# Two-layer trunk: Winograd-style feed-forward blocks with linear and attention mixers

A Trainium2 kernel in Tile, and a series of changes to it. Each change is traced through the code, then its result is given.

`trunk` walks one list, `stream`, of weight blocks; `block` hands them out in order and `feed` prepares them up to `LOOKAHEAD` = 4 blocks ahead. Each block is split by ScalarE and VectorE into `hi` and `lo` tiles of `wpool`, and `mm3` multiplies them in three TensorE matmuls that accumulate in PSUM. Plain blocks arrive by DMA in a `w` tile; the "P" blocks of the seven-product scheme are built from `raw` tiles, which `load`, `form` and `sums` take from the `gpool` of the current `ffn`, `RAW_BUFS` = 10 slots in all. `load` runs ahead of use by `LEAD` (8 for `P1`, 5 for `P2`, 9 otherwise), and `ends[0]` marks where the current `ffn` stops in `stream`. Slots, data dependencies and the order of first writes within a tag order the engines.

## The inputs

The reference program's inputs, by name, type and shape:

~~~text
x: float32 [1, 256, 1024]
l0_ffn1_norm: float32 [1024]
l0_ffn1_w_up: float32 [1024, 5632]
l0_ffn1_w_down: float32 [2816, 1024]
l0_mix_norm: float32 [1024]
l0_w_in: float32 [1024, 3592]
l0_conv_w: float32 [4, 1536]
l0_a_log: float32 [4]
l0_dt_bias: float32 [4]
l0_gdn_norm: float32 [128]
l0_w_out: float32 [1024, 1024]
l0_ffn2_norm: float32 [1024]
l0_ffn2_w_up: float32 [1024, 5632]
l0_ffn2_w_down: float32 [2816, 1024]
l1_ffn1_norm: float32 [1024]
l1_ffn1_w_up: float32 [1024, 5632]
l1_ffn1_w_down: float32 [2816, 1024]
l1_mix_norm: float32 [1024]
l1_w_in: float32 [1024, 3072]
l1_lambda_q1: float32 [64]
l1_lambda_k1: float32 [64]
l1_lambda_q2: float32 [64]
l1_lambda_k2: float32 [64]
l1_diff_norm: float32 [128]
l1_w_out: float32 [1024, 1024]
l1_ffn2_norm: float32 [1024]
l1_ffn2_w_up: float32 [1024, 5632]
l1_ffn2_w_down: float32 [2816, 1024]
final_norm: float32 [1024]
~~~

## The kernel

This version passes the check below. Parts that the changes do not touch are left out, as marked.

~~~python
import math
from contextlib import ExitStack
import numpy as np
import concourse.bacc as bacc
import concourse.bass as bass
import concourse.tile as tile
from concourse import mybir
from concourse._compat import with_exitstack
from concourse.bass_utils import run_bass_kernel_spmd
F32 = mybir.dt.float32
F32R = mybir.dt.float32r
AF = mybir.ActivationFunctionType
ALU = mybir.AluOpType
AX = mybir.AxisListType
PSUM = bass.MemoryType.PSUM
P = 128
D = 1024
S = 256
NT = S // P
KD = D // P
FF = 2816
KF = FF // P
H = 4
EPS = 1e-6
CW = 512
BLK = 1024
SMALL_PAD, PAD0, PAD1 = 96, 56, 88
W_BUFS = 5
S_BUFS = 5
LOOKAHEAD = 4
LEAD, RAW_BUFS = {"P1": 8, "P2": 5}, 10
GDN_STEPS, RET_STEPS, GDN_LAG = 2, 3, 2
LAMBDA_INIT = 0.8 - 0.6 * math.exp(-0.3)
BIG = 1.0e30
TRIPLE = ((1, "gate"), (3, "up"), (4, "last"))
MATE, LAST = 2, 5
LEVELS = (1, 2, 4, 8, 16, 32, 64)
@with_exitstack
def trunk(ctx, tc, a, out):
    nc = tc.nc
    consts = ctx.enter_context(tc.tile_pool(name="consts", bufs=1))
    consts.tile([P, 96], F32, name="pad0")
    wpool = ctx.enter_context(tc.tile_pool(name="wpool", bufs=3))
    work = ctx.enter_context(tc.tile_pool(name="work", bufs=2))
    small = ctx.enter_context(tc.tile_pool(name="small", bufs=2))
    small.tile([P, SMALL_PAD], F32, name="pad2", bufs=1)
    psA = ctx.enter_context(tc.tile_pool(name="psA", bufs=4, space=PSUM))
    psB = ctx.enter_context(tc.tile_pool(name="psB", bufs=2, space=PSUM))
    psT = ctx.enter_context(tc.tile_pool(name="psT", bufs=2, space=PSUM))
    def pA(name):
        return psA.tile([P, CW], F32, tag="acc", name=name)
    def pB(name):
        return psB.tile([P, CW], F32, tag="mx", name=name)
    def pT(name):
        return psT.tile([P, CW], F32, tag="tr", name=name)
    def cut(runs):
        r = []
        for k0, nk, n, cols in runs:
            kb = min(nk, BLK // n)
            for k in range(k0, k0 + nk, kb):
                kk = min(kb, k0 + nk - k)
                at, pieces = 0, []
                for w, c, m in cols:
                    pieces.append((at, m, w[k * P:(k + kk) * P, c:c + m].rearrange("(k p) c -> p k c", p=P)))
                    at += m
                r.append((kk, n, pieces))
        return r
    SEVEN = ("P1", "M0", "P6", "M1", "P5", "M2", "P3", "P7", "M3", "P2", "P4")
    DOWN = ("H0", "H1", "P1", "H2", "P6", "H3", "P5", "H4", "P3", "P7", "H5", "P2", "P4", "H6")
    def one(w, k0, nk, c, n=CW):
        return (k0, nk, n, [(w, c, n)])
    def seven(w, cols, n, order, **between):
        kb = BLK // n
        def quarter(i, j, p):
            r0 = (4 * i + kb * p) * P
            return w[r0:r0 + kb * P, cols[j]:cols[j] + n].rearrange("(k p) c -> p k c", p=P)
        st = {}
        r = []
        for x in order:
            if x[0] == "P":
                r += [(x, p, st, quarter, n) for p in range(4 // kb)]
            else:
                r.append(between[x[0]][int(x[1])])
        return r
    def up_runs(w, first=False):
        mates = {"gate": [one(w, 0, 8, MATE * CW)], "up": [one(w, 0, 8, FF + MATE * CW)],
                 "last": [(0, 8, CW, [(w, LAST * CW, 256), (w, FF + LAST * CW, 256)])]}
        r = cut(([one(w, 0, 1, 0), one(w, 1, 1, 0), one(w, 2, 6, 0)] if first else [one(w, 0, 8, 0)])
                + [one(w, 0, 8, FF)])
        for c, mate in TRIPLE:
            r += seven(w, (c * CW, FF + c * CW), CW, SEVEN, M=cut(mates[mate]))
        return r
    def down_runs(w):
        return seven(w, (0, CW), CW, DOWN, H=cut([one(w, 8, KF - 8, 0)])) + cut([one(w, 8, KF - 8, CW)])
    def in0_runs(w):
        r = [one(w, 0, 8, 512), one(w, 0, 8, 0), one(w, 0, 8, 2048, 264), one(w, 0, 8, 1024),
             one(w, 0, 8, 2312, 256)]
        return r + [one(w, 0, 8, c) for c in (2568, 3080, 1536)]
    def in1_runs(w):
        r = [one(w, k0, 4, c * CW) for k0 in (0, 4) for c in (3, 4)]
        return r + [one(w, 0, 8, c * CW) for c in (5, 0, 1, 2)]
    def out_runs(w, first):
        return [one(w, k0, 4, c * CW) for k0 in (first, 4 - first) for c in (0, 1)]
    stream, ends = [], []
    for l, w_in, w_out, in_runs, out_first in ((0, a["l0_w_in"], a["l0_w_out"], in0_runs, 4),
                                               (1, a["l1_w_in"], a["l1_w_out"], in1_runs, 4)):
        for f in (1, 2):
            stream += up_runs(a[f"l{l}_ffn{f}_w_up"], not stream) + down_runs(a[f"l{l}_ffn{f}_w_down"])
            ends.append(len(stream))
            if f == 1:
                stream += cut(in_runs(w_in) + out_runs(w_out, out_first))
    ready = []
    pos = [0, 0]
    spool = [None]
    loaded = [0]
    def load(x, p, st, quarter, n):
        def raw(nm):
            if nm not in st:
                st[nm] = spool[0].tile([P, BLK], F32, tag="raw", name="raw", bufs=RAW_BUFS)
            return st[nm]
        for nm, *src in {"P1": (("a", (0, 0)),), "P6": (("t", (0, 1), (0, 0)), ("d", (1, 1))),
                         "P7": (("b", (0, 1), (1, 1)),), "P2": (("c", (1, 0)),)}.get(x, ()):
            v = raw(nm + str(p)).rearrange("p (k n) -> p k n", n=n)
            nc.sync.dma_start(out=v, in_=quarter(*src[0], p))
            if src[1:]:
                nc.gpsimd.dma_start(out=v, in_=quarter(*src[1], p), accum_op=ALU.add)
    def form(x, p, st):
        def new():
            return spool[0].tile([P, BLK], F32, tag="raw", name="raw", bufs=RAW_BUFS)
        g = {k[0]: v for k, v in st.items() if k[1] == str(p)}
        if x == "P6":
            st[f"u{p}"] = g["u"] = new()
            nc.vector.tensor_tensor(out=g["u"], in0=g["t"], in1=g["d"], op=ALU.add)
        return g[{"P1": "a", "P6": "u", "P7": "b", "P5": "t", "P2": "c", "P4": "u", "P3": "d"}[x]]
    def feed():
        i = pos[1]
        pos[1] += 1
        hi = wpool.tile([P, BLK], F32R, tag="hi", name=f"hi{i}", bufs=S_BUFS)
        lo = wpool.tile([P, BLK], F32R, tag="lo", name=f"lo{i}", bufs=S_BUFS)
        w = None
        if not isinstance(stream[i][0], str):
            k, n, pieces = stream[i]
            w = wpool.tile([P, BLK], F32, tag="w", name=f"w{i}", bufs=W_BUFS)
            wv = w[:, :k * n].rearrange("p (k n) -> p k n", n=n)
            for at, m, src in pieces:
                nc.sync.dma_start(out=wv[:, :, at:at + m], in_=src)
        some = 0
        while loaded[0] < len(stream) and loaded[0] <= i + LEAD.get(stream[loaded[0]][0], 9):
            if isinstance(stream[loaded[0]][0], str):
                if spool[0] is None or loaded[0] >= ends[0] or some == 2:
                    break
                some += 1
                load(*stream[loaded[0]])
            loaded[0] += 1
        if w is None:
            n = stream[i][4]
            k = BLK // n
            w = form(*stream[i][:3])
        nc.scalar.copy(out=hi[:, :k * n], in_=w[:, :k * n])
        nc.vector.tensor_tensor(out=lo[:, :k * n], in0=w[:, :k * n], in1=hi[:, :k * n].bitcast(F32), op=ALU.subtract)
        if stream[i][0] == "P6":
            nc.gpsimd.dma_start(out=w.rearrange("p (k n) -> p k n", n=n), in_=stream[i][3](1, 0, stream[i][1]),
                                accum_op=ALU.add)
        ready.append((k, hi[:, :k * n].rearrange("p (k n) -> p k n", n=n),
                      lo[:, :k * n].rearrange("p (k n) -> p k n", n=n)))
    def block():
        while pos[1] < len(stream) and pos[1] <= pos[0] + LOOKAHEAD:
            feed()
        pos[0] += 1
        return ready.pop(0)
    tasks = []
    speed = {}
    def spawn(g, steps=1):
        tasks.append(g)
        speed[g] = steps
        return g
    def tick():
        for g in list(tasks):
            for _ in range(speed[g]):
                if g in tasks and next(g, "end") == "end":
                    tasks.remove(g)
    def finish(g):
        while g in tasks:
            tick()
    x_sb = consts.tile([P, NT, D], F32, name="x_sb")
    ident = consts.tile([P, P], F32, name="ident")
    norms = consts.tile([P, 6, KD], F32, name="norms")
# ... lines 188 to 196 left out
    ones = consts.tile([P, P], F32, name="ones")
    nc.gpsimd.memset(ones, 1.0)
    mhalf = consts.tile([P, 16], F32, name="mhalf")
    consts.tile([P, 64], F32, name="pad1")
    nc.gpsimd.memset(mhalf, -0.5)
    xT_hi = consts.tile([P, KD, S], F32R, name="xT_hi")
    xT_lo = consts.tile([P, KD, S], F32R, name="xT_lo")
    def split(hi, lo, src, scale=None):
        if scale is None:
            nc.scalar.copy(out=hi, in_=src)
            nc.vector.tensor_tensor(out=lo, in0=src, in1=hi.bitcast(F32), op=ALU.subtract)
        else:
            nc.scalar.activation(out=hi, in_=src, func=AF.Identity, scale=scale)
            nc.vector.scalar_tensor_tensor(out=lo, in0=src, scalar=scale, in1=hi.bitcast(F32),
                                           op0=ALU.mult, op1=ALU.subtract)
    def rsqrt(dst, src, scale, n):
        v = small.tile([P, 16], F32, tag="rsq", name="rsq")
        nc.vector.tensor_scalar(out=v[:, :n], in0=src, scalar1=scale, scalar2=EPS, op0=ALU.mult, op1=ALU.add)
        nc.gpsimd.tensor_tensor(out=dst, in0=v[:, :n], in1=mhalf[:, :n], op=ALU.pow)
    class Norm:
        pass
    def new_norm(idx):
        n = Norm()
        n.idx = idx
        n.ss = small.tile([P, 2, NT], F32, tag="ss", name=f"ss{idx}")
        n.rstd = small.tile([P, NT], F32, tag="rstd", name=f"rstd{idx}")
        return n
    def x_half_stats(n, half):
        for t in range(NT):
            sq = work.tile([P, CW], F32, tag="sq", name="sq")
            nc.scalar.activation(out=sq, in_=x_sb[:, t, half * CW:(half + 1) * CW], func=AF.Square,
                                 accum_out=n.ss[:, half, t:t + 1])
        if half == 1:
            tot = small.tile([P, NT], F32, tag="tot", name="tot")
            nc.vector.tensor_tensor(out=tot, in0=n.ss[:, 0, :], in1=n.ss[:, 1, :], op=ALU.add)
            rsqrt(n.rstd, tot, 1.0 / D, NT)
    def x_half_transpose(n, half):
        for kp in range(2):
            ps = pT("xtr")
            for j in range(2):
                k = half * 4 + kp * 2 + j
                for t in range(NT):
                    nc.tensor.transpose(ps[:, j * S + t * P: j * S + (t + 1) * P],
                                        x_sb[:, t, k * P:(k + 1) * P], ident)
            for j in range(2):
                k = half * 4 + kp * 2 + j
                split(xT_hi[:, k, :], xT_lo[:, k, :], ps[:, j * S:(j + 1) * S], norms[:, n.idx, k:k + 1])
    def mm3(ps, xh, xl, wh, wl, start, stop, more=False):
        nc.tensor.matmul(ps, lhsT=xh, rhs=wh, start=start, stop=False, skip_group_check=more)
        nc.tensor.matmul(ps, lhsT=xh, rhs=wl, start=False, stop=False, skip_group_check=more)
        nc.tensor.matmul(ps, lhsT=xl, rhs=wh, start=False, stop=stop, skip_group_check=more)
    def xs_run(pss, hi, lo, k0, nk, kmin=0, kmax=KD - 1, t_major=False):
        k = k0
        while k < k0 + nk:
            kk, wh, wl = block()
            parts = [(k + i, wh[:, i, :], wl[:, i, :]) for i in range(kk)]
            k += kk
            if t_major and k + 4 > k0 + nk:
                while k < k0 + nk:
                    kk, wh, wl = block()
                    parts += [(k + i, wh[:, i, :], wl[:, i, :]) for i in range(kk)]
                    k += kk
            order = [(p, t) for p in parts for t in range(NT)]
            if t_major and k == k0 + nk:
                order.sort(key=lambda o: o[1])
            for (ki, whi, wli), t in order:
# ... lines 263 to 265 left out
    def residual(ps, half, scale):
        for t in range(NT):
            dst = x_sb[:, t, half * CW:(half + 1) * CW]
            nc.vector.scalar_tensor_tensor(out=dst, in0=ps[t], scalar=scale, in1=dst, op0=ALU.mult, op1=ALU.add)
    def half_done(ps, half, scale, n):
        residual(ps, half, scale)
        if n is not None:
            x_half_stats(n, half)
            yield
            x_half_transpose(n, half)
    fstate = {}
    def final(y, hf, fpool):
        cs = slice(hf * CW, (hf + 1) * CW)
        if hf == 0:
            fstate["ss"] = small.tile([P, NT, 2], F32, tag="fss", name="fss")
        ss = fstate["ss"]
        fin = fpool.tile([P, CW], F32, tag="post", name="fin", bufs=4)
        nc.gpsimd.dma_start(out=fin, in_=a["final_norm"][:, cs])
        for t in range(NT):
            xv = x_sb[:, t, cs]
            nc.vector.scalar_tensor_tensor(out=xv, in0=y[t], scalar=0.5, in1=xv, op0=ALU.mult, op1=ALU.add)
            sq = work.tile([P, CW], F32, tag="sq", name="sq")
# ... lines 288 to 291 left out
            xf = fpool.tile([P, CW], F32, tag="post", name="xf", bufs=4)
            nc.vector.tensor_tensor(out=xf, in0=xv, in1=fin, op=ALU.mult)
            tot = small.tile([P, 1], F32, tag="ftot", name="ftot")
            nc.vector.tensor_tensor(out=tot, in0=ss[:, t, 0:1], in1=ss[:, t, 1:2], op=ALU.add)
            rstd = small.tile([P, 1], F32, tag="frstd", name="frstd")
            rsqrt(rstd, tot, 1.0 / D, 1)
            o1 = work.tile([P, CW], F32, tag="og", name="o1")
            nc.vector.tensor_scalar(out=o1, in0=xf, scalar1=rstd, scalar2=None, op0=ALU.mult)
            nc.sync.dma_start(out=out[t * P:(t + 1) * P, CW:D], in_=o1)
            o0 = work.tile([P, CW], F32, tag="on", name="o0")
            nc.scalar.activation(out=o0, in_=x_sb[:, t, 0:CW], func=AF.Identity, scale=rstd)
            nc.scalar.dma_start(out=out[t * P:(t + 1) * P, 0:CW], in_=o0)
    def ffn(n, nxt):
        with tc.tile_pool(name="gpool", bufs=1) as gpool:
            gT_hi = gpool.tile([P, KF, S], F32R, name="gT_hi")
            gT_lo = gpool.tile([P, KF, S], F32R, name="gT_lo")
            forms = {}
            def sums(src_hi, src_lo):
# ... lines 310 to 312 left out
                xf = [gpool.tile([P, 4, S], F32, tag="raw", name="xf", bufs=RAW_BUFS) for _ in range(2)]
# ... lines 314 to 319 left out
                keep = gpool.tile([P, 4, P], F32, tag="post", name="keep", bufs=4)
                for nm, i0, i1, op in (("P5", q[0, 1], q[1, 1], ALU.subtract), ("P6", None, q[0, 0], ALU.subtract),
                                       ("P3", None, q[1, 0], ALU.add), ("P7", q[0, 0], q[0, 1], ALU.subtract)):
                    nc.vector.tensor_tensor(out=keep, in0=keep if i0 is None else i0, in1=i1, op=op)
                    hi = gpool.tile([P, 4, P], F32R, tag="fh" + nm, name="fh" + nm)
                    lo = gpool.tile([P, 4, P], F32R, tag="fl" + nm, name="fl" + nm)
# ... lines 326 to 328 left out
            def product(x, ps, more=False):
                hi, lo = forms[x]
                for p in range(2):
                    kk, wh, wl = block()
                    for i in range(kk):
                        mm3(ps, hi[:, 2 * p + i, :], lo[:, 2 * p + i, :], wh[:, i, :], wl[:, i, :],
                            not more and p == 0 and i == 0, p == 1 and i == kk - 1, more)
                    tick()
            def post(nm):
                return gpool.tile([P, CW], F32, tag="post", name=nm, bufs=4)
            def tt(out, in0, in1, op=ALU.add):
                nc.vector.tensor_tensor(out=out, in0=in0, in1=in1, op=op)
            def silu(src, t, width=CW, tag="og"):
                s = work.tile([P, CW], F32, tag=tag, name="s")
                nc.scalar.activation(out=s[:, :width], in_=src, func=AF.Silu, scale=n.rstd[:, t:t + 1])
                return s
            def times(src, s, t, width=CW):
                g = work.tile([P, CW], F32, tag="on", name="g")
                nc.vector.scalar_tensor_tensor(out=g[:, :width], in0=src, scalar=n.rstd[:, t:t + 1],
                                               in1=s[:, :width], op0=ALU.mult, op1=ALU.mult)
                return g
            def turn(c, gs, width):
                yield
                yield
                nk = width // P
                for t in range(NT):
                    ps = pT("gtr")
                    for j in range(nk):
                        nc.tensor.transpose(ps[:, j * P:(j + 1) * P], gs[t][:, j * P:(j + 1) * P], ident)
                    split(gT_hi[:, 4 * c:4 * c + nk, t * P:(t + 1) * P],
                          gT_lo[:, 4 * c:4 * c + nk, t * P:(t + 1) * P],
                          ps[:, :width].rearrange("p (k n) -> p k n", n=P))
            def chunk_out(c, gate, up, width):
                gs = [times(up[t], silu(gate[t], t, width), t, width) for t in range(NT)]
                next(spawn(turn(c, gs, width)))
            kept = []
            def seven_and(c, mate):
# ... lines 366 to 377 left out
                xs_run(m, xT_hi, xT_lo, 4, 2)
                product("P3", pc, True)
                u0 = post("u0")
                tt(u0, pc, q, ALU.subtract)
# ... lines 382 to 386 left out
                elif mate == "up":
                    next(spawn(turn(MATE, [times(m[t], kept.pop(0), t) for t in range(NT)], CW)))
                else:
                    chunk_out(LAST, [p[:, :256] for p in m], [p[:, 256:] for p in m], 256)
                product("P2", pa, True)
                g0 = times(u0, silu(pa, 0), 0)
                product("P4", pd, True)
                tt(q, q, pd)
                next(spawn(turn(c, [g0, times(r, silu(q, 1), 1)], CW)))
            spool[0] = gpool
            sm = spawn(sums(xT_hi, xT_lo))
            gate = [pA("gate") for _ in range(NT)]
# ... lines 399 to 405 left out
            def seven_down(y):
                sm = spawn(sums(gT_hi, gT_lo))
                k = [8]
                def rest(m):
                    xs_run(y, gT_hi, gT_lo, k[0], 2 * m, kmin=8, kmax=KF - 1)
                    k[0] += 2 * m
                def into(t, hf, v, scale):
                    dst = x_sb[:, t, hf * CW:(hf + 1) * CW]
                    nc.vector.scalar_tensor_tensor(out=dst, in0=v, scalar=scale, in1=dst, op0=ALU.mult, op1=ALU.add)
# ... lines 415 to 429 left out
                rest(1)
                product("P3", pc, True)
                into(0, 1, pc, 0.5)
                product("P7", pd)
                tt(r, r, pd, ALU.subtract)
                into(1, 1, r, 0.5)
                rest(1)
                product("P2", pa, True)
                into(0, 0, pa, 0.5)
                product("P4", pd, True)
                into(1, 0, pd, 0.5)
                rest(1)
            for hf in range(2):
                y = [pA("y"), pB("y")]
                if hf == 0:
                    seven_down(y)
                else:
                    xs_run(y, gT_hi, gT_lo, 8, KF - 8, kmin=8, kmax=KF - 1, t_major=nxt is None)
                if nxt is None:
                    final(y, hf, gpool)
                    continue
                g = spawn(half_done(y, hf, 0.5, nxt))
                next(g, None)
            spool[0] = None
            ends.pop(0)
    def out_proj(oT_hi, oT_lo, nxt, first, need):
        ys = [[pA(f"y{h}") for _ in range(NT)] for h in range(2)]
        second = 4 - first
        for k0 in (first, second):
            finish(need[k0])
            for h in range(2):
                xs_run(ys[h], oT_hi, oT_lo, k0, 4, kmin=first, kmax=second + 3)
                if k0 == second:
                    g = spawn(half_done(ys[h], h, 1.0, nxt))
                    next(g, None)
    def head_norm(o_ps, gate, scale, tag, pool):
        sq = work.tile([P, CW], F32, tag="sq", name="sq")
        nc.scalar.activation(out=sq, in_=o_ps, func=AF.Square)
        ss = small.tile([P, H], F32, tag="hss", name="hss")
        nc.vector.tensor_reduce(out=ss, in_=sq.rearrange("p (h d) -> p h d", d=P), axis=AX.X, op=ALU.add)
        rs = small.tile([P, H], F32, tag="hrs", name="hrs")
        rsqrt(rs, ss, scale, H)
        og = work.tile([P, H, P], F32, tag="og", name="og")
        if gate is not None:
            nc.vector.tensor_tensor(out=og, in0=o_ps.rearrange("p (h d) -> p h d", d=P),
                                    in1=gate.rearrange("p (h d) -> p h d", d=P), op=ALU.mult)
        else:
            nc.vector.tensor_copy(out=og, in_=o_ps.rearrange("p (h d) -> p h d", d=P))
        o = pool.tile([P, H, P], F32, tag="on" + tag, name="on")
        nc.vector.tensor_tensor(out=o, in0=og, in1=rs.unsqueeze(2).to_broadcast([P, H, P]), op=ALU.mult)
        return o
    def o_transpose(o, t, k0, oT_hi, oT_lo, scale=None):
        ps = pT("otr")
        for h in range(H):
            nc.tensor.transpose(ps[:, h * P:(h + 1) * P], o[:, h, :], ident)
        split(oT_hi[:, k0:k0 + H, t * P:(t + 1) * P], oT_lo[:, k0:k0 + H, t * P:(t + 1) * P],
              ps.rearrange("p (h n) -> p h n", n=P), scale)
    def rope(dst, ps, rstd, cos, sin, nh, dim):
        hd = dim // 2
        pv = ps.rearrange("p (h d) -> p h d", d=dim)
        b = work.tile([P, CW], F32, tag="sq", name="ropeb")
        bv = b[:, :nh * dim].rearrange("p (h d) -> p h d", d=dim)
        def mul(o, i0, i1):
            if rstd is None:
                nc.vector.tensor_tensor(out=o, in0=i0, in1=i1, op=ALU.mult)
            else:
                nc.vector.scalar_tensor_tensor(out=o, in0=i0, scalar=rstd, in1=i1, op0=ALU.mult, op1=ALU.mult)
        mul(dst, pv, cos.unsqueeze(1).to_broadcast([P, nh, dim]))
# ... lines 498 to 500 left out
    def mixer0(n, nxt):
        with tc.tile_pool(name="m0", bufs=1) as mp, tc.tile_pool(name="m0w", bufs=2) as mw:
            oT_hi = mp.tile([P, KD, S], F32R, name="oT_hi")
            oT_lo = mp.tile([P, KD, S], F32R, name="oT_lo")
            convw = mp.tile([P, 12, 4], F32, name="convw")
            nc.gpsimd.dma_start(out=convw, in_=a["convw"])
            gdnv = mp.tile([P, 9], F32, name="gdnv")
            nc.gpsimd.dma_start(out=gdnv, in_=a["gdnv"])
            SMALL0 = {nm: mp.tile([P, NT, H], F32, name=nm)
                      for nm in ("beta", "g", "gt0", "gt1", "gt2", "sp", "gcum", "kbs", "qs")}
            ea = mp.tile([P, H], F32, name="ea")
            ss = mp.tile([P, 2, NT, H], F32, name="qkss")
            rqk = mp.tile([P, 2, NT, H], F32, name="qkrs")
            ksc = mp.tile([P, H], F32, name="ksc")
            ab = mp.tile([P, NT, 8], F32, name="ab")
            mp.tile([P, PAD0], F32, name="pad")
            tri = mp.tile([P, P], F32, name="tri")
            nc.gpsimd.dma_start(out=tri, in_=a["c_tri"])
            lmask = mp.tile([P, len(LEVELS), P], F32, name="lmask")
            nc.gpsimd.dma_start(out=lmask, in_=a["c_level"])
            trineg = mp.tile([P, P], F32, name="trineg")
            nc.gpsimd.dma_start(out=trineg, in_=a["c_trineg"])
            rope64 = mp.tile([P, 2, NT, 64], F32, name="rope64")
            nc.gpsimd.dma_start(out=rope64, in_=a["c_rope64"])
            rmask = mp.tile([P, H, S], F32, name="rmask")
            nc.gpsimd.dma_start(out=rmask, in_=a["c_ret"])
            cT = [mp.tile([P, H, S], F32, tag=f"c{i}", name=f"c{i}") for i in range(3)]
            sz = mp.tile([P, NT, CW], F32, name="sz")
            srg = mp.tile([P, NT, CW], F32, name="srg")
            rv = mp.tile([P, NT, CW], F32, name="rv")
            rqT = mp.tile([P, 2, S], F32, name="rqT")
            rkT = mp.tile([P, 2, S], F32, name="rkT")
            have = set()
            def sq_tile(tag, name):
                return mp.tile([P, H, P], F32, tag=tag, name=name)
            def hv(ps):
                return ps.rearrange("p (h n) -> p h n", n=P)
            def hb(v):
                return v.unsqueeze(2).to_broadcast([P, H, P])
            def bh(m):
                return m.unsqueeze(1).to_broadcast([P, H, P])
            conv_todo = []
            def conv_in(acc, w, tag):
                yn = []
                for t in range(NT):
                    y = mp.tile([P, CW], F32, tag=f"{tag}{t}", name="yn")
                    nc.scalar.activation(out=y, in_=acc[t], func=AF.Identity, scale=n.rstd[:, t:t + 1])
                    yn.append(y)
                conv_todo.extend((w, j, yn) for j in (0, 2))
            def conv():
                done = 0
                while done < 6:
                    if conv_todo:
                        w, j0, yn = conv_todo.pop(0)
                        ps = pB("cv")
                        for j in range(2):
# ... lines 557 to 559 left out
                        for j in range(2):
                            c = 4 * w + j0 + j
                            y = ps[:, j * S:(j + 1) * S]
                            z = mw.tile([P, S], F32, tag="zc", name="zc")
# ... lines 564 to 575 left out
            def wait(*what):
                while not all(x in have for x in what):
                    yield
            def four(ps, *pairs):
                for h in range(H):
                    for i, (l, r) in enumerate(pairs):
                        nc.tensor.matmul(ps[:, h * P:(h + 1) * P], lhsT=l[:, h, :], rhs=r[:, h, :], start=i == 0,
                                         stop=i == len(pairs) - 1)
            HALVES = (slice(0, 64), slice(64, P))
            def diag(ps, l, r):
                for h in range(H):
                    for q in HALVES:
                        nc.tensor.matmul(hv(ps)[q, h, q], lhsT=l[:, h, q], rhs=r[:, h, q], start=True, stop=True)
            def four_t(ps, src):
                for h in range(H):
                    nc.tensor.transpose(ps[:, h * P:(h + 1) * P], src[:, h, :], ident)
            def gdn():
                NH = NT * H
                bv, av = ab[:, :, 0:4], ab[:, :, 4:8]
                def sm(name):
                    return SMALL0[name]
                def flat(v):
                    return v.rearrange("p t h -> p (t h)")
                def bc(v):
                    return v.unsqueeze(1).to_broadcast([P, NT, H])
# ... lines 601 to 624 left out
                def natural(wi, nm):
                    nat[nm] = [sq_tile(f"{nm}n{t}", nm + "n") for t in range(NT)]
                    for t in range(NT):
                        ps = pT("nt")
                        four_t(ps, cT[wi][:, :, t * P:(t + 1) * P])
                        nc.scalar.copy(out=nat[nm][t], in_=hv(ps))
                        sq = work.tile([P, CW], F32, tag="sq", name="sq")
                        nc.scalar.activation(out=sq, in_=ps, func=AF.Square)
                        nc.vector.tensor_reduce(out=ss[:, wi, t], in_=hv(sq), axis=AX.X, op=ALU.add)
                    rsqrt(flat(rqk[:, wi]), flat(ss[:, wi]), 1.0, NH)
# ... lines 635 to 638 left out
                gps = pT("gc")
                nc.tensor.matmul(gps[:, 0:NH], lhsT=tri, rhs=flat(g), start=True, stop=True)
                nc.vector.tensor_copy(out=flat(gcum), in_=gps[:, 0:NH])
                gl = pT("gl")
                nc.tensor.matmul(gl[:, 0:H], lhsT=ones, rhs=g[:, 0, :], start=True, stop=True)
                nc.vector.tensor_tensor(out=ksc, in0=gl[:, 0:H], in1=gcum[:, 0, :], op=ALU.subtract)
                DT, E1 = [], None
                for t in range(NT):
                    R = pB("R")
                    for h in range(H):
                        nc.tensor.matmul(R[:, h * P:(h + 1) * P], lhsT=g[:, t, h:h + 1].to_broadcast([P, P]), rhs=tri,
                                         start=True, stop=True)
                    dt_ = sq_tile(f"DT{t}", "DT")
                    nc.vector.tensor_tensor(out=dt_, in0=hv(R), in1=hb(gcum[:, t]), op=ALU.subtract)
# ... lines 653 to 657 left out
                    nc.scalar.activation(out=dt_, in_=dt_, func=AF.Exp)
                    DT.append(dt_)
                nc.scalar.activation(out=ksc, in_=ksc, func=AF.Exp)
                have.add("DT")
# ... lines 662 to 665 left out
                def back(src, sc, tag, t):
                    tmp = sq_tile(f"um{t}", "kq")
                    nc.vector.tensor_tensor(out=tmp, in0=nat[src][t], in1=hb(sc[:, t]), op=ALU.mult)
                    ps = pT("kqT")
                    four_t(ps, tmp)
                    dst = sq_tile(f"{tag}{t}", tag)
                    nc.scalar.copy(out=dst.rearrange("p h n -> p (h n)"), in_=ps)
                    return dst
# ... lines 674 to 677 left out
                U, QK = [None, None], [None, None]
# ... lines 679 to 692 left out
                def levels(t):
# ... lines 694 to 704 left out
                    nc.gpsimd.memset(Pm, 0.0)
                    for li in range(1, len(LEVELS)):
                        ps = pB("P")
                        if li == len(LEVELS) - 1:
                            pv_ = hv(ps)[64:P, :, 0:64]
                            for h in range(H):
                                nc.tensor.matmul(pv_[:, h, :], lhsT=um[:, h, 64:P], rhs=X[t][:, h, 0:64],
                                                 start=True, stop=True)
                            nc.scalar.copy(out=Pm[64:P, :, 0:64], in_=pv_)
                            yield
                            pz = pT("PZ")
                            zv = hv(pz)[0:64, :, 64:P]
                            for h in range(H):
                                nc.tensor.matmul(zv[:, h, :], lhsT=Pm[:, h, 0:64], rhs=Z[t][:, h, 64:P],
                                                 start=True, stop=True)
                            nc.vector.tensor_scalar(out=Z[t][0:64, :, 64:P], in0=zv, scalar1=-1.0, scalar2=None,
                                                    op0=ALU.mult)
                            yield
                            break
                        diag(ps, um, X[t])
                        for q in HALVES:
# ... lines 726 to 737 left out
                    if t == 0:
# ... lines 739 to 759 left out
                        o_transpose(on0, 0, 0, oT_hi, oT_lo, gdnv[:, 8:9])
                    else:
                        yield from wait("r1")
                        ps = pB("u1")
# ... lines 764 to 771 left out
                def masked(t, li):
                    um = sq_tile(f"um{t}", "um")
                    nc.vector.tensor_tensor(out=um, in0=U[t], in1=bh(lmask[:, li, :]), op=ALU.mult)
                    return um
# ... lines 776 to 797 left out
                lag = GDN_LAG
                while gens:
                    for i, lv in enumerate(list(gens)):
                        if len(gens) == 2 and i == 1 and lag:
                            lag -= 1
                            continue
# ... lines 804 to 806 left out
            def slot(tag, name):
                v = mp.tile([P, H, S], F32, tag=tag, name=name)
                return v.rearrange("p h n -> p (h n)").rearrange("p (t h n) -> p t h n", t=2, n=P)
            def retention():
                ro = [pA("ro") for _ in range(NT)]
                for h in range(H):
                    r0 = (h % 2) * 64
                    kT, qT = rkT[r0:r0 + 64, h // 2, :], rqT[r0:r0 + 64, h // 2, :]
                    ps = pT("rs")
                    nc.tensor.matmul(ps[:, 0:S], lhsT=kT[:, 0:P], rhs=qT, start=True, stop=True)
                    nc.tensor.matmul(ps[:, S:S + P], lhsT=kT[:, P:S], rhs=qT[:, P:S], start=True, stop=True)
                    pr = mw.tile([P, 384], F32, tag="pr", name="pr")
                    nc.vector.tensor_tensor(out=pr[:, 0:S], in0=ps[:, 0:S], in1=rmask[:, h, :], op=ALU.mult)
                    nc.vector.tensor_tensor(out=pr[:, S:384], in0=ps[:, S:384], in1=rmask[:, h, 0:P], op=ALU.mult)
                    yield
                    hs = slice(h * P, (h + 1) * P)
                    nc.tensor.matmul(ro[0][:, hs], lhsT=pr[:, 0:P], rhs=rv[:, 0, hs], start=True, stop=True)
                    nc.tensor.matmul(ro[1][:, hs], lhsT=pr[:, P:S], rhs=rv[:, 0, hs], start=True, stop=False)
                    nc.tensor.matmul(ro[1][:, hs], lhsT=pr[:, S:384], rhs=rv[:, 1, hs], start=False, stop=True)
                for t in range(NT):
                    on = head_norm(ro[t], srg[:, t], 1.0 / P, "r", mp)
                    yield
                    o_transpose(on, t, 4, oT_hi, oT_lo)
            def raw_in(pss, off, tag):
                rs_ = []
                for t in range(NT):
                    r = mp.tile([P, S], F32, tag=f"{tag}{t}", name="raw")
                    nc.scalar.activation(out=r, in_=pss[t][:, off:off + S], func=AF.Identity, scale=n.rstd[:, t:t + 1])
                    rs_.append(r)
                return rs_
            def rope_pair(raws, dstT):
                for t in range(NT):
                    rn = mw.tile([P, H, 64], F32, tag="rn", name="rn")
                    rope(rn, raws[t], None, rope64[:, 0, t], rope64[:, 1, t], H, 64)
                    yield
                    ps = pT("rT")
                    rnf = rn.rearrange("p h d -> p (h d)")
                    for j in range(2):
                        nc.tensor.transpose(ps[:, j * P:(j + 1) * P], rnf[:, j * P:(j + 1) * P], ident)
                    nc.scalar.copy(out=dstT[:, :, t * P:(t + 1) * P],
                                   in_=ps[:, :S].rearrange("p (j n) -> p j n", n=P))
# ... lines 848 to 865 left out
            for which in range(3):
                acc = [pA("zz") for _ in range(NT)]
                xs_run(acc, xT_hi, xT_lo, 0, 8)
                for t in range(NT):
                    sc = n.rstd[:, t:t + 1]
                    if which == 0:
                        nc.scalar.activation(out=rv[:, t, :], in_=acc[t], func=AF.Identity, scale=sc)
                    else:
                        nc.scalar.activation(out=(srg if which == 1 else sz)[:, t, :], in_=acc[t], func=AF.Silu,
                                             scale=sc)
                if which == 0:
                    def ropes():
                        yield from rope_pair(rqr, rqT)
                        yield from rope_pair(rkr, rkT)
# ... lines 880 to 886 left out
    def mixer1(n, nxt):
        with tc.tile_pool(name="m1", bufs=1) as mp, tc.tile_pool(name="m1w", bufs=2) as mw:
            oT_hi = mp.tile([P, KD, S], F32R, name="oT_hi")
            oT_lo = mp.tile([P, KD, S], F32R, name="oT_lo")
            lamv = mp.tile([P, 4, 64], F32, name="lamv")
            nc.gpsimd.dma_start(out=lamv, in_=a["lamv"])
            dnorm = mp.tile([P, 1], F32, name="dnorm")
            nc.gpsimd.dma_start(out=dnorm, in_=a["dnorm"])
            lam = mp.tile([P, 1], F32, name="lam")
            dot = mp.tile([P, 2], F32, name="dot")
            dnl = mp.tile([P, 1], F32, name="dnl")
            den = mp.tile([P, NT, H], F32, name="den")
            mp.tile([P, PAD1], F32, name="pad")
            rope64 = mp.tile([P, 2, NT, 64], F32, name="rope64")
            nc.gpsimd.dma_start(out=rope64, in_=a["c_rope64"])
            rope128 = mp.tile([P, 2, NT, P], F32, name="rope128")
            nc.gpsimd.dma_start(out=rope128, in_=a["c_rope128"])
            amask = mp.tile([P, 384], F32, name="amask")
            nc.gpsimd.dma_start(out=amask, in_=a["c_causal"])
            dmask = mp.tile([P, 384], F32, name="dmask")
            nc.gpsimd.dma_start(out=dmask, in_=a["c_dil_add"])
            dwt = mp.tile([P, 384], F32, name="dwt")
            nc.gpsimd.dma_start(out=dwt, in_=a["c_dil_w"])
            qT = [mp.tile([P, H, S], F32, name=f"qT{i}") for i in range(4)]
            v = [mp.tile([P, NT, CW], F32, name=f"v{i}") for i in range(2)]
            for i in range(2):
                pr = mw.tile([P, 64], F32, tag="lpr", name="lpr")
# ... lines 914 to 916 left out
            def make_lam():
                nc.scalar.activation(out=dot, in_=dot, func=AF.Exp)
                nc.vector.tensor_tensor(out=lam, in0=dot[:, 0:1], in1=dot[:, 1:2], op=ALU.subtract)
                nc.vector.tensor_scalar(out=lam, in0=lam, scalar1=LAMBDA_INIT, scalar2=None, op0=ALU.add)
            def rope_t(pss, dstT, tab, nh, dim):
                rns = []
                for t in range(NT):
                    rn = mw.tile([P, nh, dim], F32, tag="rn", name="rn")
                    rope(rn, pss[t], n.rstd[:, t:t + 1], tab[:, 0, t], tab[:, 1, t], nh, dim)
                    rns.append(rn)
                yield
                for t in range(NT):
# ... lines 929 to 933 left out
            RNG = ((0, P), (P, 384))
            def scores(q, k, mask, tag):
                ps = pB("sc")
                nc.tensor.matmul(ps[:, 0:P], lhsT=q[:, 0:P], rhs=k[:, 0:P], start=True, stop=True)
                nc.tensor.matmul(ps[:, P:384], lhsT=q[:, P:S], rhs=k, start=True, stop=True)
                s = mw.tile([P, 384], F32, tag="s" + tag, name="s")
                m = mw.tile([P, 2], F32, tag="m" + tag, name="m")
                for i, (c0, c1) in enumerate(RNG):
                    nc.vector.tensor_tensor_reduce(out=s[:, c0:c1], in0=ps[:, c0:c1], in1=mask[:, c0:c1], scale=1.0,
                                                   scalar=-3.0e38, op0=ALU.add, op1=ALU.max, accum_out=m[:, i:i + 1])
                return s, m
            def p_transpose(p):
                ps = pT("pT")
                for j in range(3):
                    nc.tensor.transpose(ps[:, j * P:(j + 1) * P], p[:, j * P:(j + 1) * P], ident)
                pt = mw.tile([P, 384], F32, tag="pt", name="pt", bufs=4)
                nc.scalar.copy(out=pt, in_=ps[:, :384])
                return pt
            def pv(o, pt, vv, h):
                hs = slice(h * P, (h + 1) * P)
                nc.tensor.matmul(o[0][:, hs], lhsT=pt[:, 0:P], rhs=vv[:, 0, hs], start=True, stop=True)
                nc.tensor.matmul(o[1][:, hs], lhsT=pt[:, P:S], rhs=vv[:, 0, hs], start=True, stop=False)
                nc.tensor.matmul(o[1][:, hs], lhsT=pt[:, S:384], rhs=vv[:, 1, hs], start=False, stop=True)
            def dilated():
                sc = P ** -0.5
                pts = []
                for h in range(H):
# ... lines 961 to 965 left out
                    p = mw.tile([P, 384], F32, tag="pa", name="p")
# ... lines 967 to 974 left out
                    yield
                    pts.append(p_transpose(p))
                yield
                while "v" not in have:
                    yield
                for h2 in range(0, H, 2):
                    ps = pB("do")
                    for h in (h2, h2 + 1):
                        hs = slice(h * P, (h + 1) * P)
                        c0 = (h - h2) * S
                        nc.tensor.matmul(ps[:, c0:c0 + P], lhsT=v[0][:, 0, hs], rhs=pts[h][:, 0:P], start=True,
                                         stop=True)
                        nc.tensor.matmul(ps[:, c0 + P:c0 + S], lhsT=v[0][:, 0, hs], rhs=pts[h][:, P:S], start=True,
# ... lines 988 to 992 left out
            def differential():
                sc = 64 ** -0.5
                pts = []
                for h in range(H):
                    ps_, ls = [], []
                    for i2 in range(2):
# ... lines 999 to 1001 left out
                        l = mw.tile([P, 2], F32, tag=f"l{i2}", name="l")
# ... lines 1003 to 1026 left out
            def evac(acc, c):
                if c in (2, 5):
                    for t in range(NT):
                        nc.scalar.activation(out=v[c // 3][:, t, :], in_=acc[t], func=AF.Identity,
                                             scale=n.rstd[:, t:t + 1])
                    return
                i = c if c < 2 else c - 1
                next(spawn(rope_t(acc, qT[i], rope128 if c < 2 else rope64, H if c < 2 else 2 * H, P if c < 2 else 64)))
# ... lines 1035 to 1056 left out
    def first(n):
        yield
        x_half_transpose(n, 1)
        for half in range(2):
            x_half_stats(n, half)
# ... lines 1062 to 1064 left out
    def step(fn, idx):
        nxt = new_norm(idx + 1)
        fn(nrm[0], nxt)
        nrm[0] = nxt
# ... lines 1069 to 1111 left out
_WEIGHTS = ["l0_ffn1_w_up", "l0_ffn1_w_down", "l0_w_in", "l0_w_out", "l0_ffn2_w_up", "l0_ffn2_w_down",
            "l1_ffn1_w_up", "l1_ffn1_w_down", "l1_w_in", "l1_w_out", "l1_ffn2_w_up", "l1_ffn2_w_down"]
_NORMS = ["l0_ffn1_norm", "l0_mix_norm", "l0_ffn2_norm", "l1_ffn1_norm", "l1_mix_norm", "l1_ffn2_norm"]
def kernel(**inputs):
# ... lines 1116 to 1129 left out
    aps = {k: nc.dram_tensor(k, v.shape, mybir.dt.from_np(v.dtype), kind="ExternalInput").ap()
           for k, v in arrays.items()}
    out = nc.dram_tensor("out", (S, D), F32, kind="ExternalOutput").ap()
# ... lines 1133 to 1137 left out
~~~

## The check

Each version is built for the chip and then run in the instruction-level simulator with its race detector on. The run must end, and the outputs must be finite and agree with the reference within bounds. A version can fail by a data race (a PSUM bank conflict among them), a semaphore race, a deadlock, NaN or inf, wrong values, a read of memory that it has not written, or a refusal by the build. The simulator fills memory that was never written with NaN and refuses most reads of bytes that still belong to an earlier tile. Tile gives a tile its slot at its first write; tiles of one tag take their slots in the order in which the code first writes them, while other ready work may be reordered; a deadlock over slots is found when the kernel is built.

## Change 1, to the kernel above

~~~diff
--- before.py
+++ after.py
@@ -134,11 +134,20 @@
         return g[{"P1": "a", "P6": "u", "P7": "b", "P5": "t", "P2": "c", "P4": "u", "P3": "d"}[x]]
     def feed():
         i = pos[1]
+        while loaded[0] < len(stream) and loaded[0] <= i + LEAD.get(stream[loaded[0]][0], 9):
+            if isinstance(stream[loaded[0]][0], str):
+                if spool[0] is None or loaded[0] >= ends[0]:
+                    break
+                load(*stream[loaded[0]])
+            loaded[0] += 1
         pos[1] += 1
         hi = wpool.tile([P, BLK], F32R, tag="hi", name=f"hi{i}", bufs=S_BUFS)
         lo = wpool.tile([P, BLK], F32R, tag="lo", name=f"lo{i}", bufs=S_BUFS)
-        w = None
-        if not isinstance(stream[i][0], str):
+        if isinstance(stream[i][0], str):
+            n = stream[i][4]
+            k = BLK // n
+            w = form(*stream[i][:3])
+        else:
             k, n, pieces = stream[i]
             w = wpool.tile([P, BLK], F32, tag="w", name=f"w{i}", bufs=W_BUFS)
             wv = w[:, :k * n].rearrange("p (k n) -> p k n", n=n)
~~~

In `feed`, this change adds a `load` loop without the two-per-call limit ahead of the `hi` and `lo` tiles, and calls `form` before the old loop. Two things are to be checked: whether the first writes of `raw` tiles by `load`, `form` and `sums` can all get one of `RAW_BUFS` slots in the new order, and whether every `st` entry that `form` reads has been loaded by then.

Number a `SEVEN` from its first `P1`: `P1` 0–1, `P6` 3–4, `P5` 6–7, `P3` 9–10, `P7` 11–12, `P2` 14–15, `P4` 16–17, the next `P1` 18. `loaded[0]` only grows, so loads keep stream order and only `u` and `xf` fall between them. The fullest call is 13: the next `t1` and `d1` join `c0`, `c1`, `u0`, `u1` and the next `a0`, `a1`, `t0`, `d0`. That is ten, and `b1` had its last read in block 12. On entry to any `ffn` but the first, call -4 takes six tiles at once (the first spreads them over calls -7 to -5). `product` reads the `P6` form before the `block()` that feeds 7, so the two `xf` precede `c0`; `t0`, `d0`, `t1`, `d1`, `b0`, `b1`, `u0`, `u1` and both `xf` make ten, `a0` and `a1` being read by blocks 0 and 1. `DOWN` keeps these offsets. Every first write finds a slot.

The new loop runs before `form`, and the smallest lead is 5. The `spool[0]` and `ends[0]` tests hold the next `ffn` back until its own `gpool` is open; call -4 then still precedes `P1`. `P5`, `P3` and `P4` reuse `t`, `d` and `u`. Every entry exists.

Verdict: it passes the check.

Result: the version passed the check.

## Change 2, to the kernel above

~~~diff
--- before.py
+++ after.py
@@ -134,6 +134,12 @@
         return g[{"P1": "a", "P6": "u", "P7": "b", "P5": "t", "P2": "c", "P4": "u", "P3": "d"}[x]]
     def feed():
         i = pos[1]
+        while loaded[0] < len(stream) and loaded[0] <= i + LEAD.get(stream[loaded[0]][0], 9):
+            if isinstance(stream[loaded[0]][0], str):
+                if spool[0] is None:
+                    break
+                load(*stream[loaded[0]])
+            loaded[0] += 1
         pos[1] += 1
         hi = wpool.tile([P, BLK], F32R, tag="hi", name=f"hi{i}", bufs=S_BUFS)
         lo = wpool.tile([P, BLK], F32R, tag="lo", name=f"lo{i}", bufs=S_BUFS)
~~~

This change puts a second `load` loop at the top of `feed`, with neither the `ends[0]` test nor the `some` limit, and keeps the old loop. Two things are to be checked: whether every `raw` tile that `load` makes comes from the `gpool` of the `ffn` that consumes it, and whether the `raw` tiles requested in one call fit the `RAW_BUFS` slots in their order of first write.

In `stream`, `l1_ffn1` follows `l0_ffn2` directly. Number its blocks from 0: eight plain, `P1` 8–9, M0 10, `P6` 11–12, M1 13, `P5` 14–15. With `LOOKAHEAD` = 4, calls 0–3 run while `l0_ffn2` consumes its last blocks and `spool[0]` is its `gpool`. Leads 8 and 9 admit blocks 8, 9, 11 and 12, so `a0`, `a1`, `t0`, `d0`, `t1`, `d1` belong to a pool that closes before `form` reads them. Call 11 takes `u0` from the new `gpool`. `gT` and `raw` need 84 KiB per `gpool`; two plus 60 KiB of `wpool` exceed the 208 KiB the Trainium skill ("SBUF — State Buffer") gives. The new pool lies on the old one's bytes.

Six tiles in one call fit ten slots, but `u0` waits for `t0` and `d0` to be released. Their readers include the sum that writes `u0`, and block 14's `hi`, which follows block 11's `hi`, the copy of `u0`. Block 13's `hi` stays behind it, so its `w` is never read. M1, M2, M3 and the next M0, M1 fill `W_BUFS` = 5; the next M2's `w` gets no slot.

Verdict: it deadlocks.

Result: the version deadlocked.

~~~text
DeadlockException: Deadlock detected!
Tile w252_5684 (needed by I-5685, InstDMACopy from kernel.py::152) is waiting for a slot of tag 'w' of pool 'wpool' (bufs=5); all of that tag's slots are held by w231_5347, w234_5401, w239_5486, w246_5578, w249_5630.
If the tiles on a line above must be live at the same time, raise bufs= for their tag or give some of them another tag.
  line 1139, in kernel: with tile.TileContext(nc) as tc:
~~~

## Change 3, to the kernel above

~~~diff
--- before.py
+++ after.py
@@ -101,14 +101,12 @@
         return r + [one(w, 0, 8, c * CW) for c in (5, 0, 1, 2)]
     def out_runs(w, first):
         return [one(w, k0, 4, c * CW) for k0 in (first, 4 - first) for c in (0, 1)]
-    stream, ends = [], []
-    for l, w_in, w_out, in_runs, out_first in ((0, a["l0_w_in"], a["l0_w_out"], in0_runs, 4),
-                                               (1, a["l1_w_in"], a["l1_w_out"], in1_runs, 4)):
-        for f in (1, 2):
-            stream += up_runs(a[f"l{l}_ffn{f}_w_up"], not stream) + down_runs(a[f"l{l}_ffn{f}_w_down"])
-            ends.append(len(stream))
-            if f == 1:
-                stream += cut(in_runs(w_in) + out_runs(w_out, out_first))
+    stream = (up_runs(a["l0_ffn1_w_up"], True) + down_runs(a["l0_ffn1_w_down"])
+              + cut(in0_runs(a["l0_w_in"]) + out_runs(a["l0_w_out"], 4))
+              + up_runs(a["l0_ffn2_w_up"]) + down_runs(a["l0_ffn2_w_down"])
+              + up_runs(a["l1_ffn1_w_up"]) + down_runs(a["l1_ffn1_w_down"])
+              + cut(in1_runs(a["l1_w_in"]) + out_runs(a["l1_w_out"], 4))
+              + up_runs(a["l1_ffn2_w_up"]) + down_runs(a["l1_ffn2_w_down"]))
     ready = []
     pos = [0, 0]
     spool = [None]
@@ -134,28 +132,25 @@
         return g[{"P1": "a", "P6": "u", "P7": "b", "P5": "t", "P2": "c", "P4": "u", "P3": "d"}[x]]
     def feed():
         i = pos[1]
+        while loaded[0] < len(stream) and loaded[0] <= i + LEAD.get(stream[loaded[0]][0], 9):
+            if isinstance(stream[loaded[0]][0], str):
+                if spool[0] is None:
+                    break
+                load(*stream[loaded[0]])
+            loaded[0] += 1
         pos[1] += 1
         hi = wpool.tile([P, BLK], F32R, tag="hi", name=f"hi{i}", bufs=S_BUFS)
         lo = wpool.tile([P, BLK], F32R, tag="lo", name=f"lo{i}", bufs=S_BUFS)
-        w = None
-        if not isinstance(stream[i][0], str):
+        if isinstance(stream[i][0], str):
+            n = stream[i][4]
+            k = BLK // n
+            w = form(*stream[i][:3])
+        else:
             k, n, pieces = stream[i]
             w = wpool.tile([P, BLK], F32, tag="w", name=f"w{i}", bufs=W_BUFS)
             wv = w[:, :k * n].rearrange("p (k n) -> p k n", n=n)
             for at, m, src in pieces:
                 nc.sync.dma_start(out=wv[:, :, at:at + m], in_=src)
-        some = 0
-        while loaded[0] < len(stream) and loaded[0] <= i + LEAD.get(stream[loaded[0]][0], 9):
-            if isinstance(stream[loaded[0]][0], str):
-                if spool[0] is None or loaded[0] >= ends[0] or some == 2:
-                    break
-                some += 1
-                load(*stream[loaded[0]])
-            loaded[0] += 1
-        if w is None:
-            n = stream[i][4]
-            k = BLK // n
-            w = form(*stream[i][:3])
         nc.scalar.copy(out=hi[:, :k * n], in_=w[:, :k * n])
         nc.vector.tensor_tensor(out=lo[:, :k * n], in0=w[:, :k * n], in1=hi[:, :k * n].bitcast(F32), op=ALU.subtract)
         if stream[i][0] == "P6":
@@ -451,7 +446,6 @@
                 g = spawn(half_done(y, hf, 0.5, nxt))
                 next(g, None)
             spool[0] = None
-            ends.pop(0)
     def out_proj(oT_hi, oT_lo, nxt, first, need):
         ys = [[pA(f"y{h}") for _ in range(NT)] for h in range(2)]
         second = 4 - first
~~~

This change writes `stream` as one expression, drops `ends` and the `some` limit, and runs the `load` loop first in `feed`, with `form` before the plain-block DMA branch. Two things are to be checked: whether the `raw` tiles in `RAW_BUFS` slots can be released in the new order of first writes, and whether each `load` near an `ffn` boundary uses the `gpool` that is open when `form` reads it.

Number an `ffn` from 0, eight plain blocks first: `P1` 8–9, M0 10, `P6` 11–12, M1 13, `P5` 14–15, M3 21, the next `P1` 26. Inside one `ffn` the fullest call is 21, where `c0`, `c1`, `u0`, `u1` and six tiles of the next seven make ten. `RAW_BUFS` covers that, provided all of them come from one `gpool`.

`l1_ffn1` follows `l0_ffn2` directly, and `LOOKAHEAD` = 4 runs its calls 0–3 while the old `gpool` is `spool[0]`. Only `spool[0] is None` now stops a load, so blocks 8, 9, 11 and 12 put `a0`, `a1`, `t0`, `d0`, `t1`, `d1` there. Call 11 takes `u0` from the new `gpool`. Two `gpool`s (84 KiB each in `gT` and `raw`) and 60 KiB of `wpool` pass the 208 KiB in the Trainium skill ("SBUF — State Buffer"), so the new pool waits for the old bytes.

`t0` is released only after the sum writing `u0` and after block 14's `hi`, which is ordered behind block 11's `hi`, a copy of `u0`. Block 13's `w` is never read; M1, M2, M3, M0, M1 hold all five `w` slots and the second M2 waits forever.

Verdict: it deadlocks.

Result: the version deadlocked.

~~~text
DeadlockException: Deadlock detected!
Tile w252_5684 (needed by I-5685, InstDMACopy from kernel.py::153) is waiting for a slot of tag 'w' of pool 'wpool' (bufs=5); all of that tag's slots are held by w231_5347, w234_5401, w239_5486, w246_5578, w249_5630.
If the tiles on a line above must be live at the same time, raise bufs= for their tag or give some of them another tag.
  line 1127, in kernel: with tile.TileContext(nc) as tc:
~~~

## Change 4, to the kernel above

~~~diff
--- before.py
+++ after.py
@@ -134,28 +134,25 @@
         return g[{"P1": "a", "P6": "u", "P7": "b", "P5": "t", "P2": "c", "P4": "u", "P3": "d"}[x]]
     def feed():
         i = pos[1]
+        while loaded[0] < len(stream) and loaded[0] <= i + LEAD.get(stream[loaded[0]][0], 9):
+            if isinstance(stream[loaded[0]][0], str):
+                if spool[0] is None or loaded[0] >= ends[0]:
+                    break
+                load(*stream[loaded[0]])
+            loaded[0] += 1
         pos[1] += 1
         hi = wpool.tile([P, BLK], F32R, tag="hi", name=f"hi{i}", bufs=S_BUFS)
         lo = wpool.tile([P, BLK], F32R, tag="lo", name=f"lo{i}", bufs=S_BUFS)
-        w = None
-        if not isinstance(stream[i][0], str):
+        if isinstance(stream[i][0], str):
+            n = stream[i][4]
+            k = BLK // n
+            w = form(*stream[i][:3])
+        else:
             k, n, pieces = stream[i]
             w = wpool.tile([P, BLK], F32, tag="w", name=f"w{i}", bufs=W_BUFS)
             wv = w[:, :k * n].rearrange("p (k n) -> p k n", n=n)
             for at, m, src in pieces:
                 nc.sync.dma_start(out=wv[:, :, at:at + m], in_=src)
-        some = 0
-        while loaded[0] < len(stream) and loaded[0] <= i + LEAD.get(stream[loaded[0]][0], 9):
-            if isinstance(stream[loaded[0]][0], str):
-                if spool[0] is None or loaded[0] >= ends[0] or some == 2:
-                    break
-                some += 1
-                load(*stream[loaded[0]])
-            loaded[0] += 1
-        if w is None:
-            n = stream[i][4]
-            k = BLK // n
-            w = form(*stream[i][:3])
         nc.scalar.copy(out=hi[:, :k * n], in_=w[:, :k * n])
         nc.vector.tensor_tensor(out=lo[:, :k * n], in0=w[:, :k * n], in1=hi[:, :k * n].bitcast(F32), op=ALU.subtract)
         if stream[i][0] == "P6":
~~~

This change moves the `load` loop to the top of `feed`, ahead of the `w` DMA, keeps its `ends[0]` test and removes the `some` limit. Two things are to be checked: whether a `raw` load waiting for a slot on `nc.sync` never depends on a `w` DMA issued behind it, and whether the `raw` tiles of `load`, `form` and `sums` fit `RAW_BUFS` in their new order.

Number a `SEVEN` from its first `P1`: `P6` 3–4, `P5` 6–7, `P3` 9–10, `P7` 11–12, M3 13, `P2` 14–15, `P4` 16–17, the next `P1` 18–19 and `P6` 21–22. Call 13 loads the next `t1` and `d1` ahead of M3's `w` DMA. The last slots they can need belonged to `b0` and `b1`, last read by blocks 11 and 12, both fed earlier. Block 12's `hi` needs block 7's slot, and block 7's matmuls stand in the code before the `block()` that feeds 13. No `raw` load waits for a `w` behind it.

At call 13 the live tiles are `c0`, `c1`, `u0`, `u1` and the next `a0`, `a1`, `t0`, `d0`, `t1`, `d1`: ten, equal to `RAW_BUFS`. On entry to any `ffn` but the first, call -4 takes six tiles in one go, held back by `spool[0]` or `ends[0]` until the `ffn`'s own `gpool` is open. `product` reads the `P6` form before feeding block 7, so both `xf` come before `c0`. With `a0` and `a1` read by blocks 0 and 1, `t0`, `d0`, `t1`, `d1`, `b0`, `b1`, `u0`, `u1` and two `xf` are again ten. The order can be served.

Verdict: it passes the check.

Result: the version passed the check.

## Change 5, on top of change 1

~~~diff
--- before.py
+++ after.py
@@ -134,12 +134,6 @@
         return g[{"P1": "a", "P6": "u", "P7": "b", "P5": "t", "P2": "c", "P4": "u", "P3": "d"}[x]]
     def feed():
         i = pos[1]
-        while loaded[0] < len(stream) and loaded[0] <= i + LEAD.get(stream[loaded[0]][0], 9):
-            if isinstance(stream[loaded[0]][0], str):
-                if spool[0] is None or loaded[0] >= ends[0]:
-                    break
-                load(*stream[loaded[0]])
-            loaded[0] += 1
         pos[1] += 1
         hi = wpool.tile([P, BLK], F32R, tag="hi", name=f"hi{i}", bufs=S_BUFS)
         lo = wpool.tile([P, BLK], F32R, tag="lo", name=f"lo{i}", bufs=S_BUFS)
~~~

This change removes the unlimited `load` loop at the top of `feed`, leaving the loop limited by `some`, which runs after `form`. Two things are to be checked: whether earlier calls have loaded every `st` entry that `form` reads for block `i`, and whether the `u` tiles that `form` writes ahead of that call's loads leave an order of `raw` first writes that `RAW_BUFS` slots can serve.

Number a `SEVEN` from its first `P1`: `P1` 0–1, `P6` 3–4, `P7` 11–12, M3 13, `P2` 14–15, `P4` 16–17, the next `P1` 18–19 and `P6` 21–22. Any `ffn` but the first, which loads earlier, starts at call -4, which loads both `P1` entries; call -3 loads both `P6` entries. Later, calls 9 and 10 load `P2`, five calls early. Call 10 stops after two strings, so 18 loads in call 11, 19 and 21 in call 12, 22 in call 13. `P5`, `P3` and `P4` reuse `t`, `d`, `u`. Everything `form` reads was loaded by an earlier call.

`b0` loads in call 2; call 3 writes `u0` and then loads `b1`; call 4 writes `u1`. Both `xf` precede `c0`, since `product` reads the `P6` form before feeding block 7. With `a0` and `a1` read by blocks 0 and 1, `t0`, `d0`, `t1`, `d1`, `b0`, `u0`, `b1`, `u1` and two `xf` make ten. In call 13, `c0`, `c1`, `u0`, `u1` and the next six make ten, `b1` having been read by block 12. `RAW_BUFS` serves each first write.

Verdict: it passes the check.

Result: the version passed the check.

## Change 6, to the kernel above

~~~diff
--- before.py
+++ after.py
@@ -134,6 +134,12 @@
         return g[{"P1": "a", "P6": "u", "P7": "b", "P5": "t", "P2": "c", "P4": "u", "P3": "d"}[x]]
     def feed():
         i = pos[1]
+        while loaded[0] < len(stream) and loaded[0] <= i + LEAD.get(stream[loaded[0]][0], 9):
+            if isinstance(stream[loaded[0]][0], str):
+                if spool[0] is None or loaded[0] >= ends[0]:
+                    break
+                load(*stream[loaded[0]])
+            loaded[0] += 1
         pos[1] += 1
         hi = wpool.tile([P, BLK], F32R, tag="hi", name=f"hi{i}", bufs=S_BUFS)
         lo = wpool.tile([P, BLK], F32R, tag="lo", name=f"lo{i}", bufs=S_BUFS)
~~~

This change adds a `load` loop with the `ends[0]` test but no `some` limit at the top of `feed`, and keeps the old loop and the later `form` call. Two things are to be checked: whether the old loop loads no `stream` entry a second time, and whether the `raw` tiles first written by one call's loads leave slots among `RAW_BUFS` for those of `form` and `sums`.

Both loops use the same `loaded[0]`, which rises by one after each entry, and the same local `i`; `pos[1] += 1` changes neither. `spool[0]` and `ends[0]` do not change inside `feed`. Whatever stops the new loop (the lead, the stream's end, a missing `gpool` or `ends[0]`) stops the old one at its first test with `some` = 0. No entry is loaded twice.

Number a `SEVEN` from its first `P1`: `P6` 3–4, `P7` 11–12, `P2` 14–15, `P4` 16–17, the next `P1` 18–19, `P6` 21–22. On entry to any `ffn` but the first, call -4 loads `a0`, `a1`, `t0`, `d0`, `t1`, `d1` together; `b0` and `b1` follow in calls 2 and 3, `u0` and `u1` in 3 and 4. `product` reads the `P6` form before feeding 7, so `sums` asks for its two `xf` ahead of `c0`. Blocks 0 and 1 read `a0` and `a1`; the other eight plus two `xf` are ten. In call 13, `c0`, `c1`, `u0`, `u1` and the next six are ten, since block 12 was the last reader of `b1`. `RAW_BUFS` = 10 is met but never exceeded, so `form` and `sums` get their slots.

Verdict: it passes the check.

Result: the version passed the check.
